# A change to a kernel

A Trainium2 kernel in raw Bass. Each change is traced through the code before it is run; then its result is given, and at the end why.

## The inputs

From the reference program:

~~~python
D_MODEL = 1024
BATCH = 1
SEQ = 512
DEPTH = 4
N_MIXERS = 3
N_A_LAYERS = (DEPTH + 2) // 3
N_B_LAYERS = (DEPTH + 1) // 3
N_C_LAYERS = DEPTH // 3
NORM_EPS = 1e-6
NEG_BIG = -1e30
LB_FLOOR = 1e-30
A_WIDTH = D_MODEL
A_HEAD_DIM = 128
A_HEADS = A_WIDTH // A_HEAD_DIM
A_CHUNK = 64
B_HEAD_DIM = 64
B_HEADS = D_MODEL // B_HEAD_DIM
B_WIDTH = B_HEADS * B_HEAD_DIM
DILATED_GROUPS = ((128, 1), (512, 4), (2048, 16))
B_N_GROUPS = len(DILATED_GROUPS)
ALIBI_MAX_EXP = 8.0
C_WIDTH = D_MODEL
C_CHUNK = 128
C_GROUPS = 8
C_GROUP_DIM = C_WIDTH // C_GROUPS
kernel_name = 'hybrid_hgrn2_dilated_gmlp'
_drawn_inputs = setup_inputs
def setup_inputs(seed: int = 0) -> dict:
    key = jax.random.key(seed)
    ks = jax.random.split(key, 16)
    nrm = jax.random.normal
    f32 = jnp.float32
    return {
        'x': nrm(ks[0], (BATCH, SEQ, D_MODEL), f32),
        'norm_w': 1.0 + 0.02 * nrm(ks[1], (DEPTH, D_MODEL), f32),
        'a_w_in': nrm(ks[2], (N_A_LAYERS, D_MODEL, 4 * A_WIDTH), f32) * D_MODEL ** -0.5,
        'a_lower_bounds': 0.1 * nrm(ks[3], (N_A_LAYERS, A_WIDTH), f32),
        'a_o_norm_w': 1.0 + 0.02 * nrm(ks[4], (N_A_LAYERS, A_HEAD_DIM), f32),
        'a_w_out': nrm(ks[5], (N_A_LAYERS, A_WIDTH, D_MODEL), f32) * A_WIDTH ** -0.5,
        'b_w_in': nrm(ks[6], (N_B_LAYERS, D_MODEL, (3 * B_N_GROUPS + 1) * B_WIDTH), f32) * D_MODEL ** -0.5,
        'b_q_norm_w': 1.0 + 0.02 * nrm(ks[7], (N_B_LAYERS, B_N_GROUPS, B_HEAD_DIM), f32),
        'b_k_norm_w': 1.0 + 0.02 * nrm(ks[8], (N_B_LAYERS, B_N_GROUPS, B_HEAD_DIM), f32),
        'b_w_out': nrm(ks[9], (N_B_LAYERS, B_WIDTH, D_MODEL), f32) * B_WIDTH ** -0.5,
        'c_w_in': nrm(ks[10], (N_C_LAYERS, D_MODEL, 3 * C_WIDTH), f32) * D_MODEL ** -0.5,
        'c_v_norm_w': 1.0 + 0.02 * nrm(ks[11], (N_C_LAYERS, C_WIDTH), f32),
        'c_v_norm_b': 0.02 * nrm(ks[12], (N_C_LAYERS, C_WIDTH), f32),
        'c_w_s': nrm(ks[13], (N_C_LAYERS, C_GROUPS, C_CHUNK, C_CHUNK), f32) * C_CHUNK ** -0.5,
        'c_b_s': 1.0 + 0.1 * nrm(ks[14], (N_C_LAYERS, C_GROUPS, C_CHUNK), f32),
        'c_w_out': nrm(ks[15], (N_C_LAYERS, C_WIDTH, D_MODEL), f32) * C_WIDTH ** -0.5,
    }
def setup_inputs(seed=0):
    import zlib
    import numpy as np
    out = dict(_drawn_inputs(seed))
    spreads = {}
    factors = {'a_lower_bounds': 8.0,
     'a_o_norm_w': 3.845,
     'b_q_norm_w': 8.0,
     'b_k_norm_w': 8.0,
     'c_v_norm_w': 8.0,
     'c_v_norm_b': 8.0}
    for name, (base, spread) in spreads.items():
        noise = np.random.default_rng([zlib.crc32(name.encode()), seed]).standard_normal(out[name].shape)
        drawn = base * np.exp(spread * noise) if base else spread * noise
        out[name] = __import__('jax').numpy.asarray(drawn.astype(out[name].dtype))
    for name, factor in factors.items():
        out[name] = (out[name] * factor).astype(out[name].dtype)
    return out
~~~

## The kernel

This version passes the check below. Parts that the changes do not touch are left out, as marked.

~~~python
from contextlib import ExitStack
import numpy as np
import concourse.bass as bass
from concourse import mybir
F32 = mybir.dt.float32
F32R = mybir.dt.float32r
U8 = mybir.dt.uint8
ALU = mybir.AluOpType
ACT = mybir.ActivationFunctionType
AX = mybir.AxisListType.X
P = 128
D = 1024
S = 512
KT = D // P
TT = S // P
HEADS = D // P
# ... lines 17 to 21 left out
A_PARTS = (1, 0, 2, 3)
B_PARTS = (0, 1, 3, 4, 5, 6, 7, 8, 2, 9)
A_CHUNKS, B_CHUNKS, OUT_CHUNKS = len(A_PARTS), len(B_PARTS), 8
# ... lines 25 to 33 left out
QUADS = (2, 8, 32)
G_STEPS = 2 + len(QUADS)
KEPT = 2 + 3 * len(QUADS)
# ... lines 37 to 39 left out
GELU_SCALE = 2 * (2 / np.pi) ** 0.5
# ... lines 41 to 48 left out
LAYER_IN = (HEADS * A_CHUNKS, HEADS * B_CHUNKS, C_V_CHUNKS + C_UG_CHUNKS, HEADS * A_CHUNKS)
IN0 = [sum(LAYER_IN[:n]) + OUT_CHUNKS * n for n in range(4)]
# ... lines 51 to 53 left out
def a_ring(par, c):
    return c // 2 * HALF + c % 2
def a_last_ring(par, c):
# ... lines 57 to 86 left out
    before = np.where(j >= i, j - i - P, MASKED)
# ... lines 88 to 96 left out
def build(nc, x, norm_w, a_w_in, a_lower_bounds, a_o_norm_w, a_w_out, b_w_in, b_q_norm_w, b_k_norm_w,
# ... lines 98 to 104 left out
    with ctx:
# ... lines 106 to 117 left out
        eps = sb("eps", [P, 1])
# ... lines 119 to 146 left out
        a_ss, at = carve(at, 3, TT)
# ... lines 148 to 192 left out
        scores2 = ctx.enter_context(nc.psum_tensor("scores2", [P, 2 * S], F32))
# ... lines 194 to 229 left out
        acc_ready = sem("acc_ready")
# ... lines 231 to 244 left out
        g_ready = sem("g_ready")
        sd_done = sem("sd_done")
# ... lines 247 to 254 left out
        rs_done = sem("rs_done")
        o_ready = sem("o_ready")
        sq_done = sem("sq_done")
        oms_done = sem("oms_done")
        oroot_done = sem("oroot_done")
        on_done = sem("on_done")
        oT_ready = sem("oT_ready")
# ... lines 262 to 323 left out
        def static(v):
            return isinstance(v, int)
# ... lines 326 to 338 left out
        def h_part(buf, n, t, half):
            ks = slice(half * 4, half * 4 + 4)
# ... lines 341 to 367 left out
        def _(sp):
# ... lines 369 to 379 left out
            def load_layer(n, w, parts):
                per = len(parts)
# ... lines 382 to 397 left out
            for n in range(layers):
# ... lines 399 to 408 left out
                if n == 2:
# ... lines 410 to 412 left out
                    sp.dma_start(c_bs, c_b_s[0:1].to_broadcast([P, HEADS, P])).then_inc(s_cvec, 16)
# ... lines 414 to 422 left out
        def _(pool):
# ... lines 424 to 434 left out
            def layer_a(idx):
                H0 = HEADS * idx
# ... lines 437 to 461 left out
        def _(pe):
# ... lines 463 to 492 left out
            def wide(n, k, tiles):
                pe.wait_ge(y_lo, KT * n + k + 1)
                if k == 0:
                    pe.wait_ge(lo_done, OUT0[n] + 4)
                for t in tiles:
                    last = token_step(wide_bank(n, t)[:], None, k, t)
                    if k == KT - 1:
                        last.then_inc(out_ready, 1)
# ... lines 501 to 511 left out
            def lead_in(n):
                if n:
                    transpose_x(n, 2)
                for c in range(2):
                    if n % 3 == 0:
# ... lines 517 to 519 left out
                        pe.wait_ge(lo_done, IN0[n] + c + 1)
# ... lines 521 to 533 left out
            def v_unit(n, p, t):
                u = 4 * p + t
                bank = v_bank(u)
                if p == 0:
                    pe.wait_ge(lo_done, IN0[n] + 2)
# ... lines 539 to 541 left out
                elif u >= 4:
# ... lines 543 to 545 left out
                last.then_inc(acc_ready, 1)
            def layer_a(n, idx):
                H0 = HEADS * idx
                def body(j, par, proj, mix, end):
                    i = j * 2 + par
                    h = i + (H0 - 1)
                    prev = 1 - par
                    later = not static(h) or h > H0
                    def turn_v():
                        pe.wait_ge(v_act, h + 1)
                        if later:
# ... lines 557 to 561 left out
                    def scores(g):
                        bank = score[g]
                        pe.wait_ge(qk_lo_done, h + 1)
                        if later:
                            if g == 0:
                                pe.wait_ge(st_step, h * 3)
                            pe.wait_ge(sd_done, h * KEPT)
                        cols, to = (slice(0, S), bank[:]) if g == 0 else (slice(S, S + 256), bank[:, 0:256])
                        nc.tensor.matmul(to, ones_sq, qk_hi[:, cols], start=True, stop=False)
                        last = nc.tensor.matmul(to, ones_sq, qk_lo[:, cols], start=False, stop=True)
                        last.then_inc(g_ready, 1)
                    def quad_scores(r):
# ... lines 574 to 580 stand in the diff
                            last = nc.tensor.matmul(scores2[:, t * 256:t * 256 + 192], a_k[:, prev, tile], of,
                                                    start=True, stop=True)
                        last.then_inc(g_ready, 1)
                    def turn_k():
                        pe.wait_ge(keys_moved, h * LEVELS + LEVELS)
                        if later:
                            pe.wait_ge(kT_done, h)
                        for t in range(TT - 1):
# ... lines 589 to 591 left out
                    def states():
                        pe.wait_ge(kT_done, h + 1)
                        pe.wait_ge(vT_done, h + 1)
                        pe.wait_ge(sd_done, h * KEPT + KEPT)
# ... lines 596 to 599 left out
                    def values():
                        pe.wait_ge(sd_done, h * KEPT + KEPT)
                        pe.wait_ge(st_step, h * 3 + 3)
                        if later:
# ... lines 604 to 610 left out
                        last.then_inc(o_ready, 1)
                    def turn_o():
# ... lines 613 to 617 left out
                        last.then_inc(oT_ready, 1)
                    def bank_free(c):
                        first = static(i) and i == 0
                        if c == 0 and not first:
                            pe.wait_ge(v_act, i + H0)
                        if c == 1 and not first:
                            pe.wait_ge(gate_done, i + H0)
                        if c == 2:
                            pe.wait_ge(f_act, i + (H0 + 1))
                        if c == 3:
                            pe.wait_ge(q_done, i + (H0 + 1))
                    last_proj = static(i) and i == HEADS - 1
                    def gate_bank(*ks):
                        for k in ks:
                            if k == 0:
                                pe.wait_ge(lo_done, chunk(IN0[n], len(A_PARTS), HEADS // 2 - 1, 1, 3) + 1)
                                pe.wait_ge(q_done, H0 + HEADS)
                            last = feature_step(acc[1][:], a_last_ring(1, 3), k)
                            if k < KT - 1:
# ... lines 637 to 648 stand in the diff
                    if mix and not proj:
# ... lines 650 to 668 stand in the diff
                    if mix:
                        for g in range(2):
                            steps[g] = [lambda g=g: scores(g)]
                        steps[1].append(turn_v)
                        for r, at in ((0, 4), (1, 11), (2, 17)):
                            steps[at] = [lambda r=r: quad_scores(r)]
# ... lines 675 to 680 stand in the diff
                        for k in (KT - 3, KT - 2):
                            steps[3].append(lambda k=k: wide(n, k, (2, 3)))
                    for ks in range(len(A_PARTS) * KT):
                        c, k = divmod(ks, KT)
                        if proj and static(i) and i == 0 and c < 2:
                            last = feature_step(acc[c][:, 256:S], a_ring(par, c), k, slice(256, S))
                            if k == KT - 1:
                                last.then_inc(acc_ready, 1)
                        elif proj and not (last_proj and c == 3):
                            if k == 0:
                                pe.wait_ge(lo_done, chunk(IN0[n], len(A_PARTS), j, par, c) + 1)
                                bank_free(c)
                            last = feature_step(acc[c % 2][:], a_ring(par, c), k)
                            if k == KT - 1:
                                last.then_inc(acc_ready, 1)
                        for step in steps.get(ks, ()):
                            step()
                iterations(pe, body, peeled=1)
            def layer_b(n):
                def body(j, par, proj, mix, end):
# ... lines 701 to 703 left out
                    later = not static(h) or h > 0
                    def turn_qk(b, h=h, later=later):
# ... lines 706 to 712 left out
                        elif later:
                            pe.wait_ge((w_copied, w_diff)[b], h)
                        for t in range(TT):
                            of = b_raw[:, g * 4 + t, part * P:(part + 1) * P] if b < 6 else b_vf[:, t * P:(t + 1) * P]
                            last = nc.tensor.transpose(turn[b % 2][:, t * P:(t + 1) * P], of, ident[:])
# ... lines 718 to 783 left out
                    def first_half(*ks):
                        for k in ks:
                            if k == 0:
                                pe.wait_ge(vf_done, h + 1)
                                pe.wait_ge(bgate_done, h + 1)
                            wide(n, k, (0, 1))
# ... lines 790 to 823 left out
                    steps = {}
# ... lines 825 to 867 left out
            def layer_c(n):
# ... lines 869 to 890 left out
                for p in range(LAYER_IN[n] // 2):
                    if p < 4:
                        pe.wait_ge(lo_done, IN0[n] + 2 * p + 2)
# ... lines 894 to 900 left out
                    for c in range(2):
                        pe.wait_ge(lo_done, IN0[n] + 2 * p + c + 1)
# ... lines 903 to 910 left out
                        last.then_inc(acc_ready, 1)
# ... lines 912 to 929 left out
        def _(act):
            def split_hi(slot, landed_at, ring, n):
                act.wait_ge(raw_landed[slot], landed_at)
                nc.scalar.activation(w_hi[:, ring], raw[:, slot], ACT.Copy).then_inc(hi_done, 1)
            def split_chunks(n0, per, j, par, chunks, ring):
                for c in chunks:
                    slot, at = landed(n0, per, j, par, c)
                    split_hi(slot, at, ring(par, c), None)
# ... lines 938 to 940 left out
            def split_out(n, chunks):
                for c in chunks:
                    at = OUT0[n] + c
                    split_hi(at % RAW, 16 * (at // RAW + 1), OUT_RING[c], None)
# ... lines 945 to 948 left out
            def square(n, t):
# ... lines 950 to 958 left out
                nc.scalar.activation(stat[:, 4 + t:5 + t], stat[:, t:t + 1], ACT.Sqrt, scale=1.0 / D,
                                     bias=eps[:]).then_inc(root_done, 1)
# ... lines 961 to 996 left out
            def split_y(n, k):
                act.wait_ge(y_done, KT * n + k + 1)
                nc.scalar.activation(op_hi[:, k], y[:, k], ACT.Copy).then_inc(y_hi, 1)
            def output_chunks(n):
                act.wait_ge(out_ready, OUT_UNITS * n + WIDE)
                split_out(n, (7,))
                if n + 1 < layers:
                    split_first(n + 1, (0, 1))
            def layer_a(n, idx):
                H0, A0, per = HEADS * idx, ACC0[n], len(A_PARTS)
                def body(j, par, proj, mix, end):
                    i = j * 2 + par
                    h = i + (H0 - 1)
                    later = not static(h) or h > H0
                    def gate_sigmoid():
                        act.wait_ge(acc_ready, i * 4 + A0)
# ... lines 1013 to 1015 left out
                    def freed_y(*ks):
                        for k in ks:
                            act.wait_ge(h_free, (KT - 1) * (2 * idx) + k + 1)
                            split_y(n, k)
                    if mix and proj:
                        gate_sigmoid()
                    if mix:
                        act.wait_ge(vT_ready, h + 1)
                        if later:
# ... lines 1025 to 1036 stand in the diff
                        if static(i) and i == 0:
                            if n:
                                act.wait_ge(out_ready, OUT_UNITS * n)
                        else:
                            act.wait_ge(acc_ready, i * 4 + A0)
                        ring = a_last_ring if static(i) and i == HEADS - 1 else a_ring
                        split_chunks(IN0[n], per, j, par, (2, 3), ring)
                        act.wait_ge(acc_ready, i * 4 + (A0 + 1))
                        if not (static(i) and i < 2):
                            act.wait_ge(g_ready, i * G_STEPS + G_STEPS * (H0 - 1))
                        if not (static(i) and i + H0 == 0):
# ... lines 1048 to 1064 stand in the diff
                            act.wait_ge(g_ready, i * G_STEPS + (G_STEPS * (H0 - 1) + 2))
                        nc.scalar.activation(qk_hi, a_qk, ACT.Copy).then_inc(qk_hi_done, 1)
                    if proj:
                        act.wait_ge(acc_ready, i * 4 + (A0 + 3))
# ... lines 1069 to 1085 stand in the diff
                def body(j, par, proj, mix, end):
                    i = j * 2 + par
                    h = i - 1
                    later = not static(h) or h > 0
                    prev = 1 - par
                    def qk_out(b, h=h, later=later):
                        act.wait_ge(qkT_ready, h * B_TURNS + (b + 1))
                        if later:
# ... lines 1094 to 1096 left out
                        of, to = turn[b % 2][:], b_qk[:, b]
                        if g == 0:
                            of, to = by_residue(turn[b % 2]), by_token(to)
                        nc.scalar.activation(to, of, ACT.Copy, scale=vec[:, col:col + 1]).then_inc(qkT_done, 1)
                    def v_out():
                        act.wait_ge(qkT_ready, h * B_TURNS + B_TURNS)
                        if later:
# ... lines 1104 to 1106 left out
                    def exps(w, units):
                        act.wait_ge(m_done, h * B_SLOTS + (w + 1))
                        if later:
                            act.wait_ge(l_done, h * B_SLOTS + (w + 1 - B_SLOTS))
                        for k in units:
                            u = 2 * w + k
                            for e in range(2):
                                p = b_s[w % 2][:, k, e, keys_from(u):]
                                nc.scalar.activation(p, p, ACT.Exp, bias=b_m[:, 2 * u + e:2 * u + e + 1],
                                                     accum_out=b_l[:, 2 * u + e:2 * u + e + 1]).then_inc(e_done, 1)
                    def p_out(w):
                        act.wait_ge(pT_ready, h * 8 + (2 * w + 1))
                        if w or later:
# ... lines 1120 to 1132 left out
                    def weight():
                        act.wait_ge(w_diff, h + 1)
                        nc.scalar.activation(b_w, b_w, ACT.Sigmoid, scale=-1.0).then_inc(w_sig, 1)
# ... lines 1136 to 1145 left out
                    def unit(u):
                        bank = acc[u % 2]
                        act.wait_ge(acc_ready, i * B_BANKS + (B0 + u + 1))
# ... lines 1149 to 1156 left out
                    def group0_v():
                        act.wait_ge(acc_ready, i * B_BANKS + (B0 + B_UNITS + 1))
# ... lines 1159 to 1161 left out
                    def gate():
                        act.wait_ge(acc_ready, i * B_BANKS + (B0 + B_UNITS + 2))
                        if not (static(i) and i < 2):
                            act.wait_ge(bg_done, i - 1)
                        nc.scalar.activation(by_token(b_g[:, par]), by_residue(acc[1]), ACT.Copy).then_inc(bgate_done, 1)
                    def roots():
# ... lines 1168 to 1170 left out
                        nc.scalar.activation(b_rs, b_ss, ACT.Sqrt, scale=1.0 / 64, bias=eps[:]).then_inc(broot_done, 1)
                    def chunks(cs, free):
                        if free is not None:
                            act.wait_ge(acc_ready, i * B_BANKS + (B0 + free))
                        split_chunks(IN0[n], per, j, par, cs, b_ring)
                    def freed_y(k):
                        act.wait_ge(h_free, KT + k)
                        split_y(n, k)
# ... lines 1179 to 1205 left out
                    def next_chunk(c):
                        act.wait_ge(acc_ready, i * B_BANKS + (B0 + 8))
# ... lines 1208 to 1212 left out
                    if proj:
# ... lines 1214 to 1226 left out
                        if static(i) and i == HEADS - 1:
                            plan.append((98.2, lambda: act.wait_ge(acc_ready, i * B_BANKS + (B0 + B_UNITS))))
# ... lines 1229 to 1254 left out
            def layer_c(n):
# ... lines 1256 to 1262 left out
                def gelu(u, bank, width):
# ... lines 1264 to 1267 left out
                    nc.scalar.activation(c_z[:, u % 2, 0:width], c_z[:, u % 2, 0:width], ACT.Sigmoid,
                                         scale=GELU_SCALE).then_inc(sig_done, 1)
                for p in range(LAYER_IN[n] // 2):
# ... lines 1271 to 1289 left out
                    if p == 4:
                        for t in range(TT):
                            act.wait_ge(cms_done, t + 1)
                            nc.scalar.activation(c_mv[:, t, 2:3], c_mv[:, t, 1:2], ACT.Sqrt,
                                                 bias=eps[:]).then_inc(croot_done, 1)
# ... lines 1295 to 1321 left out
        def _(dve):
# ... lines 1323 to 1328 left out
            def split_lo_out(n, c):
                split_lo((OUT0[n] + c) % RAW, OUT_RING[c], OUT0[n] + c)
            def split_lo_first(n, c):
                split_lo((IN0[n] + c) % RAW, first_ring(c), IN0[n] + c)
            def scale(n, t):
# ... lines 1334 to 1360 left out
            def split_y(n, k):
                dve.wait_ge(y_hi, KT * n + k + 1)
                nc.vector.tensor_tensor(op_lo[:, k], y[:, k], op_hi[:, k].bitcast(F32),
                                        ALU.subtract).then_inc(y_lo, 1)
            def residual(n):
                def add(u):
                    if u < WIDE:
                        t, cols, of = u, slice(0, 512), wide_bank(n, u)[:]
                    else:
                        b, t = NARROW[u - WIDE]
                        cols, of = slice(512 + b * 256, 768 + b * 256), acc[u % 2][:, 0:256]
                    dve.wait_ge(out_ready, OUT_UNITS * n + u + 1)
                    nc.vector.tensor_tensor(xt[:, t, cols], xt[:, t, cols], of, ALU.add).then_inc(x_new, 1)
# ... lines 1374 to 1392 left out
            def bounds():
                steps = [0]
                def step(ins):
                    steps[0] += 1
                    ins.then_inc(bound_step, 1)
                    dve.wait_ge(bound_step, steps[0])
# ... lines 1399 to 1418 left out
            def layer_a(n, idx):
                H0 = HEADS * idx
# ... lines 1421 to 1424 left out
                def body(j, par, proj, mix, end):
# ... lines 1426 to 1428 left out
                    later = not static(h) or h > H0
                    def gate():
                        dve.wait_ge(g_act, h + 1)
                        nc.vector.tensor_tensor(a_gate[:, prev], acc[1][:], a_sig[:, 1], ALU.mult).then_inc(gate_done, 1)
                    def forget():
                        dve.wait_ge(f_act, i + (H0 + 1))
# ... lines 1435 to 1437 left out
                        dve.wait_ge(kf_done, i + (H0 + 1))
                    def decays(which):
                        for s in which:
# ... lines 1441 to 1445 left out
                            dve.wait_ge(t_step, i * LEVELS + (LEVELS * H0 + s + 1))
                    def query():
                        dve.wait_ge(q_act, i + (H0 + 1))
                        nc.vector.tensor_tensor(a_q[:, par], acc[1][:], a_sig[:, 0], ALU.mult).then_inc(q_done, 1)
                    def products():
                        q, k = a_q[:, par], a_k[:, par]
                        dve.wait_ge(q_done, i + (H0 + 1))
                        if not (static(i) and i + H0 == 0):
                            dve.wait_ge(qk_lo_done, i + H0)
                        nc.vector.tensor_tensor(a_qk[:, 0:S], q, k, ALU.mult)
                        nc.vector.tensor_tensor(q, q, a_t[:, par, 0:S], ALU.mult).then_inc(qf_done, 1)
                    def pair_products():
                        q, k = a_q[:, par], a_k[:, par]
                        dve.wait_ge(qf_done, i + (H0 + 1))
# ... lines 1460 to 1462 left out
                    def split_products():
                        dve.wait_ge(qk_hi_done, i + (H0 + 1))
                        nc.vector.tensor_tensor(qk_lo, a_qk, qk_hi.bitcast(F32), ALU.subtract).then_inc(qk_lo_done, 1)
                    def taken(g):
                        dve.wait_ge(g_ready, h * G_STEPS + (g + 1))
                    def move_queries(n):
                        m = 1 << n
                        nb = S // (2 * m)
                        start = 2 * S - 2 * S // m
                        decay = a_t[:, prev, start:start + 2 * nb].rearrange("p (b u) -> p b u", u=2)[:, :, 0]
                        q = a_q[:, prev].rearrange("p (b u m) -> p b u m", u=2, m=m)[:, :, 1, :]
                        nc.vector.tensor_tensor(q, q, decay.unsqueeze(2).to_broadcast([P, nb, m]),
                                                ALU.mult).then_inc(queries_moved, 1)
                    def moved(n):
                        dve.wait_ge(queries_moved, h * LEVELS + n)
                    def kept(count):
                        dve.wait_ge(sd_done, h * KEPT + count)
                    def far_queries(r):
                        m = QUADS[r]
                        nb = S // (4 * m)
                        start = 2 * S - 2 * S // m
                        decay = a_t[:, prev, start:start + 4 * nb].rearrange("p (b u) -> p b u", u=4)
                        q = a_q[:, prev].rearrange("p (b u m) -> p b u m", u=4, m=m)
                        far = a_far[:, prev].rearrange("p (b u m) -> p b u m", u=4, m=m)
                        moved(2 * r + 1)
                        nc.vector.tensor_tensor(far[:, :, 2:4], q[:, :, 2:4],
                                                decay[:, :, 1:3].unsqueeze(3).to_broadcast([P, nb, 2, m]),
                                                ALU.mult).then_inc(far_done, 1)
                    def farthest_queries(r):
                        m = QUADS[r]
                        nb = S // (4 * m)
                        start = 2 * S - 2 * S // m
                        decay = a_t[:, prev, start:start + 4 * nb].rearrange("p (b u) -> p b u", u=4)
                        far = a_far[:, prev].rearrange("p (b u m) -> p b u m", u=4, m=m)
                        dve.wait_ge(far_done, h * 6 + 2 * r + 1)
                        nc.vector.tensor_tensor(far[:, :, 1], far[:, :, 3],
                                                decay[:, :, 1].unsqueeze(2).to_broadcast([P, nb, m]),
                                                ALU.mult).then_inc(far_done, 1)
                    def keep_own():
                        mask = a_mask[:, 0:P].unsqueeze(1).to_broadcast([P, TT, P])
                        nc.vector.copy_predicated(a_sd, mask, score[0].rearrange("p (t c) -> p t c", t=TT)).then_inc(sd_done, 1)
                    def keep_pairs():
                        to = a_sd.rearrange("p t (b u) -> p t b u", u=2)[:, :, :, 1]
                        mask = a_mask[:, P:P + 64].unsqueeze(1).to_broadcast([P, TT, 64])
                        nc.vector.copy_predicated(to, mask, score[1][:, 0:256].rearrange("p (t b) -> p t b", t=TT)).then_inc(sd_done, 1)
                    def keep_quad(r, back):
# ... lines 1509 to 1511 left out
                        of = scores2[:].rearrange("p (t c) -> p t c", c=256)[:, :, 0:192]
                        of = of.rearrange("p t (x b c) -> p t x b c", x=2, b=nb)
                        of = (of[:, :, 0], of[:, :, 1, :, m:], of[:, :, 1, :, 0:m])[back - 1]
                        at = P + 64 + QUAD_MASK * r + (0, 96, 160)[back - 1]
                        wide = 4 * m - back * m
                        mask = a_mask[:, at:at + nb * wide].rearrange("p (b c) -> p b c", b=nb)
                        nc.vector.copy_predicated(to, mask.unsqueeze(1).to_broadcast([P, TT, nb, wide]),
                                                  of).then_inc(sd_done, 1)
                    def carry():
                        dve.wait_ge(kv_ready, h + 1)
                        if later:
                            dve.wait_ge(o_ready, h)
                        nc.vector.tensor_copy(a_st[:, 0], score[0][:, 0:P]).then_inc(st_step, 1)
                        for t in (1, 2):
                            dve.wait_ge(st_step, h * 3 + t)
                            decay = a_t[:, prev, 2 * S - 8 + t:2 * S - 7 + t]
# ... lines 1528 to 1541 stand in the diff
                    def into_y():
# ... lines 1543 to 1549 stand in the diff
                        if later:
                            dve.wait_ge(o_ready, h)
                        taken(0)
                        far_queries(0)
                        keep_own()
                        taken(1)
# ... lines 1556 to 1570 stand in the diff
                            kept(2 + 3 * r)
                            move_queries(2 * r + 1)
                            keep_quad(r, 1)
                            moved(2 * r + 2)
                            kept(3 + 3 * r)
                            move_queries(2 * r + 2)
                            keep_quad(r, 2)
                            kept(4 + 3 * r)
                            if r + 1 < len(QUADS):
                                far_queries(r + 1)
# ... lines 1581 to 1593 stand in the diff
                            if r == 2:
                                if not mix:
                                    query()
# ... lines 1597 to 1607 stand in the diff
                    if proj:
                        pair_products()
                    if mix:
                        carry()
# ... lines 1612 to 1624 stand in the diff
                dve.wait_ge(s_dist, 16)
                def body(j, par, proj, mix, end):
                    i = j * 2 + par
                    h = i - 1
                    prev = 1 - par
                    later = not static(h) or h > 0
                    def unit(u):
                        bank = acc[u % 2]
                        dve.wait_ge(u_act, i * 12 + (u + 1))
                        if mix and u % 4 == 0:
# ... lines 1635 to 1648 left out
                    def bias(w):
                        stream = w // 2
                        to_s = b_s[w % 2]
                        if w > 1 or later:
                            dve.wait_ge(pT_ready, h * 8 + 2 * (w - 1))
                        for e in range(2):
                            dve.wait_ge(s_ready, h * 8 + (2 * w + e + 1))
                            for g in (1, 2) if stream else (0,):
# ... lines 1657 to 1659 left out
                                of = score[e][:].rearrange("p (k c) -> p k c", k=2)
                                if w == 0:
                                    nc.vector.scalar_tensor_tensor(to_s[:, 0, e, P:], dist[:, P:], ratio, of[:, 0, P:],
# ... lines 1663 to 1670 left out
                    def peak(w):
                        of = b_s[w % 2]
# ... lines 1673 to 1680 left out
                    def normalise(w):
                        of, p = slice(4 * w, 4 * w + 4), b_s[w % 2]
                        dve.wait_ge(e_done, h * 16 + (4 * w + 4))
                        nc.vector.reciprocal(b_rl[:, of], b_l[:, of]).then_inc(l_done, 1)
# ... lines 1685 to 1719 left out
                    def gate():
                        dve.wait_ge(sg_done, h + 1)
                        nc.vector.tensor_tensor(b_sg, b_sg, b_g[:, prev], ALU.mult).then_inc(bg_done, 1)
                    def into_y():
                        dve.wait_ge(mg_sub, h + 1)
                        dve.wait_ge(w_sig, h + 1)
                        nc.vector.tensor_tensor(b_d, b_d, b_w, ALU.mult).then_inc(mg_mul, 1)
                        dve.wait_ge(mg_mul, h + 1)
                        nc.vector.tensor_tensor(b_d, b_d, b_t, ALU.add).then_inc(mg_add, 1)
                        dve.wait_ge(mg_add, h + 1)
                        dve.wait_ge(bg_done, h + 1)
                        nc.vector.tensor_tensor(y[:, h], b_d, b_sg, ALU.mult).then_inc(y_done, 1)
# ... lines 1732 to 1920 left out
~~~

## The check

Each version is built for the chip and then run in the instruction-level simulator with its race detector on. The run must end, and the outputs must be finite and agree with the reference within bounds. A version can fail by a data race, a semaphore race, a deadlock, NaN or inf, wrong values, a read of memory that it has not written, or a refusal by the build. The simulator fills memory that was never written with NaN and refuses most reads of bytes that still belong to an earlier tile. The race detector takes semaphore waits and drains, with what follows from them, as order. Queue order serves between TensorE's matmuls and transposes, except in the row-tile case below; on another engine it does not order a compute instruction's write after an earlier compute instruction's read, whatever the distance. It also counts as data races, when nothing orders them, two engines on one PSUM bank and 32-partition quadrant, reads included; two matmuls from different row tiles of one tiling mode into one bank and quadrant; and two Pool instructions in which different Q7 cores both read or both write the same 16 partitions, the cores being counted from each operand's start partition. A wait on an engine's compute instruction covers its earlier compute instructions. Most reads of SBUF or PSUM bytes last written under another tensor's name are refused, padding included.

## Change 1, to the kernel above

~~~diff
--- before.py
+++ after.py
@@ -574,7 +574,7 @@
                         m = QUADS[r]
                         pe.wait_ge(far_done, h * 6 + 2 * r + 2)
                         pe.wait_ge(keys_moved, h * LEVELS + 2 * r + 1)
-                        pe.wait_ge(sd_done, h * KEPT + 2 + 3 * r)
+                        pe.wait_ge(sd_done, h * KEPT + (2 + 3 * r if r or proj else 0))
                         for t in range(TT):
                             tile = slice(t * P, (t + 1) * P)
                             of = a_qq[:, prev, :, tile].rearrange("p x (h c) -> p x h c", c=4 * m)[:, :, :, m:]
@@ -637,12 +637,16 @@
                                 last.then_inc(h_free, 1)
                             else:
                                 last.then_inc(acc_ready, 1)
-                    def first_half(*ks):
+                    def first_tile(*ks):
                         for k in ks:
                             if k == 0:
                                 pe.wait_ge(v_act, h + 1)
+                            wide(n, k, (0,))
+                    def second_tile(*ks):
+                        for k in ks:
+                            if k == 0:
                                 pe.wait_ge(gate_done, h + 1)
-                            wide(n, k, (0, 1))
+                            wide(n, k, (1,))
                     def second_half(*ks):
                         for k in ks:
                             wide(n, k, (2, 3))
@@ -650,19 +654,26 @@
                         scores(0)
                         scores(1)
                         turn_v()
+                        gate_bank(3, 4, 5, 6, 7)
+                        quad_scores(0)
+                        first_tile(0, 1)
+                        second_tile(0, 1)
+                        first_tile(2)
+                        quad_scores(1)
+                        second_tile(2)
                         turn_o()
-                        quad_scores(0)
-                        gate_bank(0, 1, 2, 3, 4)
-                        quad_scores(1)
-                        gate_bank(5, 6, 7)
+                        first_tile(3)
+                        second_tile(3)
                         quad_scores(2)
-                        first_half(0, 1)
+                        first_tile(4)
+                        second_tile(4)
                         turn_k()
-                        first_half(2, 3)
+                        first_tile(5)
+                        second_tile(5)
                         states()
-                        first_half(4, 5)
+                        first_tile(6)
+                        second_tile(6)
                         values()
-                        first_half(6)
                         second_half(0, 1, 2, 3, 4)
                         return
                     steps = {}
@@ -675,6 +686,9 @@
                         steps[21] = [turn_k]
                         steps[23] = [states]
                         steps[27] = [values]
+                    if last_proj:
+                        for k in range(3):
+                            steps[24 + k] = [lambda k=k: gate_bank(k)]
                     if end:
                         steps.setdefault(3, []).append(turn_o)
                     if end and not mix:
@@ -1025,12 +1039,19 @@
                             act.wait_ge(o_ready, h)
                         nc.scalar.activation(a_vt, turn[0][:].rearrange("p (t c) -> p t c", t=TT),
                                              ACT.Copy).then_inc(vT_done, 1)
+                    def root(of):
+                        act.wait_ge(oms_done, of + 1)
+                        if not static(of) or of > 0:
+                            act.wait_ge(rs_done, of)
+                        nc.scalar.activation(a_ss[:, 1], a_ss[:, 0], ACT.Sqrt, scale=1.0 / P,
+                                             bias=eps[:]).then_inc(oroot_done, 1)
+                    last_proj = static(i) and i == HEADS - 1
                     if mix and not proj:
-                        act.wait_ge(acc_ready, i * 4 + (A0 - 1))
-                        split_out(n, (2, 3))
-                        freed_y(0, 1, 2, 3, 4)
+                        freed_y(0)
+                        root(h - 1)
+                        freed_y(1, 2)
                         gate_sigmoid()
-                        freed_y(5, 6)
+                        freed_y(3, 4, 5, 6)
                         act.wait_ge(g_ready, h * G_STEPS + 2)
                         split_out(n, (4, 5, 6))
                     if proj:
@@ -1048,17 +1069,25 @@
                             act.wait_ge(kf_done, i + H0)
                         nc.scalar.activation(a_t[:, par, 0:S], acc[0][:], ACT.Sigmoid)
                         nc.scalar.activation(a_sig[:, 2], acc[0][:], ACT.Sigmoid, scale=-1.0).then_inc(f_act, 1)
+                        if last_proj:
+                            split_out(n, (0,))
                         act.wait_ge(acc_ready, i * 4 + (A0 + 2))
                         if not (static(i) and i + H0 == 0):
                             act.wait_ge(q_done, i + H0)
                         nc.scalar.activation(a_sig[:, 0], acc[1][:], ACT.Sigmoid).then_inc(q_act, 1)
-                        split_chunks(IN0[n], per, j if par == 0 else j + 1, 1 - par, (0, 1), a_ring)
+                        if last_proj:
+                            split_out(n, (1,))
+                        else:
+                            split_chunks(IN0[n], per, j if par == 0 else j + 1, 1 - par, (0, 1), a_ring)
                     if mix:
                         act.wait_ge(kT_ready, h + 1)
                         if later:
                             act.wait_ge(kv_ready, h)
                         nc.scalar.activation(a_kt, spare[:, 0:3 * P].rearrange("p (t c) -> p t c", t=3),
                                              ACT.Copy).then_inc(kT_done, 1)
+                    if last_proj:
+                        act.wait_ge(acc_ready, i * 4 + (A0 + 3))
+                        split_out(n, (2,))
                     if proj:
                         act.wait_ge(qk_done, i + (H0 + 1))
                         if not (static(i) and i < 1):
@@ -1069,17 +1098,16 @@
                         if not (static(i) and i < 2):
                             act.wait_ge(vT_ready, i + (H0 - 1))
                         nc.scalar.activation(a_v[:, par], acc[0][:], ACT.Copy).then_inc(v_act, 1)
+                    if last_proj:
+                        split_out(n, (3,))
                     if mix:
                         act.wait_ge(o_ready, h + 1)
                         if not static(h) or h > 0:
                             act.wait_ge(oms_done, h)
                         nc.scalar.activation(a_sq, obank[:].rearrange("p (t c) -> p t c", t=TT),
                                              ACT.Square).then_inc(sq_done, 1)
-                        act.wait_ge(oms_done, h + 1)
-                        if not static(h) or h > 0:
-                            act.wait_ge(rs_done, h)
-                        nc.scalar.activation(a_ss[:, 1], a_ss[:, 0], ACT.Sqrt, scale=1.0 / P,
-                                             bias=eps[:]).then_inc(oroot_done, 1)
+                        if not last_proj:
+                            root(h)
                 iterations(act, body, peeled=1)
             def layer_b(n):
                 B0, per = ACC0[n], len(B_PARTS)
@@ -1528,14 +1556,15 @@
                             nc.vector.scalar_tensor_tensor(a_st[:, t], a_st[:, t - 1], decay,
                                                            score[0][:, t * P:(t + 1) * P],
                                                            ALU.mult, ALU.add).then_inc(st_step, 1)
-                    def o_norm():
-                        dve.wait_ge(sq_done, h + 1)
+                    def o_squares(of):
+                        dve.wait_ge(sq_done, of + 1)
                         nc.vector.tensor_reduce(a_ss[:, 0], a_sq, AX, ALU.add).then_inc(oms_done, 1)
-                        dve.wait_ge(oroot_done, h + 1)
+                    def o_norm(of):
+                        dve.wait_ge(oroot_done, of + 1)
                         nc.vector.reciprocal(a_ss[:, 2], a_ss[:, 1]).then_inc(rs_done, 1)
-                        dve.wait_ge(rs_done, h + 1)
-                        if later:
-                            dve.wait_ge(oT_ready, h)
+                        dve.wait_ge(rs_done, of + 1)
+                        if not static(of) or of > H0:
+                            dve.wait_ge(oT_ready, of)
                         nc.vector.tensor_tensor(a_on, obank[:].rearrange("p (t c) -> p t c", t=TT),
                                                 a_ss[:, 2].unsqueeze(2).to_broadcast([P, TT, P]),
                                                 ALU.mult).then_inc(on_done, 1)
@@ -1543,7 +1572,26 @@
                         dve.wait_ge(oT_ready, h)
                         nc.vector.scalar_tensor_tensor(y[:, i - 2], turn[1][:], vec[:, 16 + idx:17 + idx],
                                                        a_gate[:, par], ALU.mult, ALU.mult).then_inc(y_done, 1)
-                    if mix:
+                    last_proj = static(i) and i == HEADS - 1
+                    ring = a_last_ring if last_proj else a_ring
+                    if mix and not proj:
+                        move_queries(0)
+                        far_queries(0)
+                        farthest_queries(0)
+                        o_squares(h - 1)
+                        split_lo_out(n, 2)
+                        split_lo_out(n, 3)
+                        split_y(n, 0)
+                        dve.wait_ge(o_ready, h)
+                        taken(0)
+                        keep_own()
+                        split_y(n, 1)
+                        taken(1)
+                        kept(1)
+                        keep_pairs()
+                        gate()
+                        split_y(n, 2)
+                    elif mix:
                         move_queries(0)
                         if static(h) and h == 0:
                             dve.wait_ge(s_mask, 16)
@@ -1556,15 +1604,11 @@
                         kept(1)
                         farthest_queries(0)
                         keep_pairs()
-                    if mix and proj:
                         gate()
-                    ring = a_last_ring if static(i) and i == HEADS - 1 else a_ring
                     if proj:
                         split_lo_chunk(IN0[n], len(A_PARTS), j, par, 2, ring)
-                    if end:
+                    if end and not (mix and not proj):
                         into_y()
-                    if mix and not proj:
-                        split_lo_out(n, 2)
                     for r in range(len(QUADS)):
                         if mix:
                             taken(2 + r)
@@ -1581,13 +1625,15 @@
                             elif proj:
                                 query()
                             else:
-                                split_y(n, 2)
+                                split_y(n, 5)
                             keep_quad(r, 3)
                             if r + 1 < len(QUADS):
                                 farthest_queries(r + 1)
                         if proj:
                             if r == 0:
                                 split_lo_chunk(IN0[n], len(A_PARTS), j, par, 3, ring)
+                                if last_proj:
+                                    split_lo_out(n, 0)
                             if r == 1:
                                 forget()
                                 decays((0, 1, 2))
@@ -1597,11 +1643,11 @@
                                 decays((3, 4))
                         if mix and not proj:
                             if r == 0:
-                                split_lo_out(n, 3)
+                                split_y(n, 3)
+                                o_norm(h - 1)
                             if r == 1:
-                                gate()
-                            for k in {0: (), 1: (0, 1), 2: (3, 4, 5, 6)}[r]:
-                                split_y(n, k)
+                                split_y(n, 4)
+                                into_y()
                     if proj:
                         products()
                         decays((5, 6))
@@ -1612,13 +1658,17 @@
                     if proj:
                         split_products()
                     if mix and not proj:
+                        split_y(n, 6)
                         for c in (4, 5, 6):
                             split_lo_out(n, c)
-                    if proj:
+                    if last_proj:
+                        split_lo_out(n, 1)
+                    elif proj:
                         for c in (0, 1):
                             split_lo_chunk(IN0[n], len(A_PARTS), j if par == 0 else j + 1, 1 - par, c, a_ring)
-                    if mix:
-                        o_norm()
+                    if mix and not last_proj:
+                        o_squares(h)
+                        o_norm(h)
                 iterations(dve, body, peeled=1)
             def layer_b(n):
                 B0 = ACC0[n]
~~~

### Trace

1. The hunks, in order.
 - PE `quad_scores`: the tail's `r == 0` wait on `sd_done` drops from `h*KEPT+2` to `h*KEPT`.
 - PE tail: `first_half` is split into `first_tile`/`second_tile`; `gate_bank(3..7)` moves ahead of the quads, and `turn_o` goes after `second_tile(2)`.
 - PE head 7: `gate_bank(0..2)` at steps 24 to 26, into `acc[1]`.
 - ACT: a `root(of)` helper; the tail runs `root(h - 1)`; output chunks 0 to 3 are split in body 7.
 - DVE: `o_norm` splits into `o_squares`/`o_norm(of)`. Head 6's norm (`h - 1` in the tail) moves from body 7 into the tail. Far queries, `gate`, `split_y`, `into_y` and `split_lo_out` are reordered.

2. Iterations for the first A layer, H0 = 0. Body 7 has `h = 6` with `mix` and `proj`. The tail has i = 8, h = 7, par 0, prev 1. A last body, i = 9, has `end` without `mix`. `last_proj` holds at i = 7 only.

3. Can the relaxed quad wait overwrite live scores? In the tail `quad_scores(0)` needs `far_done >= 44`, the first `keys_moved` of head 7, and `sd_done >= 77`. KEPT is 11, so 77 means that every `keep_quad` of head 6, the last readers of `scores2`, has finished. The old `+2` covered head 7's `keep_own` and `keep_pairs`, which read `score[0]` and `score[1]`. For `scores2` as such, 77 suffices.

4. That wait also stood after head 6's norm in DVE order, and `turn_o` stood ahead of it on PE. Now quads 0 and 1 run while `obank` still holds head 6's output. Does `obank` share a bank with anything written then? `scores` has no wait on the norm in the passing kernel, so `score[0]` and `score[1]` are unlikely homes. The definition of `obank`, and part of `turn_v` and `values`, are left out, so overlap with `scores2` or `turn[0]` cannot be decided. No printed line shows such an overlap; this stays the open risk.

5. `gate_bank(0)` at ks = 24 of body 7. It waits for `lo_done` of the last gate chunk and `q_done >= 8`. DVE splits that chunk at r = 0 and runs `query()` at r = 2, after `taken(4)`, which is quad 2 at ks = 17. `query` waits for `q_act`, and ACT gives that after chunk c = 1, done at ks = 15. Nothing there depends on ks >= 24. The projection skips c = 3, so `acc[1]` is idle, and steps 24, 25 and 26 had no entries. The group stays open over `scores` and `turn_v`, which write `score` and `turn`, and closes with `gate_bank(7)`.

6. Output chunks in body 7. Formerly `split_chunks` put chunks 0 and 1 in `a_ring` places 0 and 1; `split_out` uses `OUT_RING`. `OUT_RING` is left out, but the old bytes were read by `wide` as the output chunks, so those entries should agree. Place 0 is free after c = 0: `acc_ready` at `A0+1` precedes `f_act` and `split_out(n, (0,))`. Place 1 follows the `A0+2` wait. Chunks 2 and 3 follow `A0+3` at i = 7, which equals 28 + A0 + 3 = 8*4 + A0 - 1, the old wait. `hi_done` and `lo_done` keep the chunk order 0, 1, 2, ..., 6.

7. Does `split_lo_out(n, 0)` at r = 0 hang DVE? It needs ACT past `f_act`, thus c = 0 finished at ks = 7. PE's steps up to then are `scores`, `turn_v`, `turn_o` and quad 0, whose needs (`far_done`, `sd_done+2`) DVE gave before r = 0. No cycle.

8. Head 6's norm, semaphore by semaphore. At the end of body 7 ACT squares (`sq_done` 7, after `oms_done >= 6`) and omits `root`. DVE omits both halves. Tail: `o_squares(6)` waits for `sq_done >= 7` and gives `oms_done` 7. `root(6)` waits for `oms_done >= 7` and `rs_done >= 6`, and gives `oroot_done` 7. `o_norm(6)` waits for that and for `oT_ready >= 6`. At the end the tail does `o_squares(7)`, `root(7)`, `o_norm(7)`. The second square waits for `oms_done >= 7`, the second `o_squares` follows `oroot_done >= 7`, and `root(7)` waits for `rs_done >= 7`. No `a_ss` or `a_sq` value is overwritten early, and the counts match.

9. Tail deadlock walk. DVE: far queries, `o_squares`, low parts 2 and 3, then `split_y(0)`. ACT's `freed_y(0)` needs `h_free` from `gate_bank(0)`, already in body 7. `freed_y(1, 2)` needs banks 1 and 2, also there. `gate_sigmoid` needs `gate_bank(7)`, which follows only `scores` and `turn_v`. DVE `gate` follows, so `second_tile(0)` can start. r = 0 takes quad 0, then `split_y(3)` and `o_norm(6)`.

10. PE next: `first_tile(2)` needs `y_lo` of 3; quad 1 needs `sd_done` 77 + 5 and `farthest_queries(1)`, both from r = 0 before `o_norm`. `turn_o` follows `second_tile(2)`. DVE r = 1 takes quad 1, then `split_y(4)` and `into_y`, fed by `turn_o`. Quad 2 waits for `keep_quad(1, 3)`, `farthest_queries(2)` and `keys_moved`. `first_tile(5)` needs `split_y(5)`, in the `else` at r = 2.

11. `first_tile(6)` needs `y_lo` of 7. `split_y(6)` comes after `carry()`, which waits for `states()`, and PE issues `states` before `first_tile(6)`. ACT reaches `kT_done` only after `freed_y(6)`, which needs `into_y` of r = 1; that hangs on `turn_o`, ahead of `turn_k`. All seven `split_y` calls appear once, in order. The walk closes without a loop.

12. Hazards of the moves. `far_queries(0)` no longer waits for `taken(0)`, but `scores` reads `qk_hi` and `qk_lo`, not `a_q`. It waits `moved(1)` itself. `move_queries(1)` rewrites `a_q` after `taken(2)` and `kept(2)`, and the latter covers the earlier far reads on DVE. `keep_own` still follows `o_ready >= h`, so `values` of head 6 has read `a_sd`. `gate` writes `a_gate[:, 1]` while `into_y` reads `a_gate[:, 0]`.

13. `values` for head 7 overwrites `obank` while the norm of head 6 has moved later. PE issues it after `turn_o`, whose input `a_on` is `o_norm(6)`'s output; the wait line in `turn_o` is left out, but `into_y`'s `oT_ready` presupposes it. DVE's `carry`, needed through `st_step`, also comes after `o_norm(6)` in program order, and `values` waits for `st_step` of 24. That printed wait covers the earlier DVE read.

14. Banks of the tiles. `first_tile` starts after `v_act >= h+1`, `second_tile` after `gate_done >= h+1`, the same pair as before, now one each. From `bank_free`, `v_act` frees `acc[0]` and `gate_done` frees `acc[1]`. `wide_bank` is left out; tile 0 on `acc[0]` and tile 1 on `acc[1]` fit this split.

15. Weighing: every printed wait has its increment, and no cycle appears. The riskiest access is `quad_scores(0)` and `(1)` running before head 6's `obank` is consumed; only the unseen bank assignment could break it. For the rewrite of `obank`, `values`' `st_step` wait closes the order. The forecast is a pass.

Verdict before the run: it passes the check (chance of passing: 73 in 100).

### Result

The version failed with a data race.

~~~text
PsumBankConflict: PSUM bank conflict (core 0): DVE READ(scores2) and the earlier PE WRITE(scores2) both use PSUM bank 2, partitions 0-31, and nothing orders them: the earlier instruction is PE instruction #1114 and engine DVE is only synchronized with PE instructions through #1097.
Prior Instruction I-1945 :  PE Matmult out=[dt.float32@scores2_set+256:[[1024, 128], [1, 192]]] in=[dt.float32@scratch_set+1154:[[17008, 128], [512, 2], [8, 16], [1, 6]], dt.float32@scratch_set+2688:[[17008, 128], [1, 128]]] start_tensor_calc=True stop_tensor_calc=True tile_size=(128, 128) tile_position=(0, 0) 
Current Instruction I-11849 : DVE CopyPredicated wait:S[g_ready]>=36 out=[dt.float32@scratch_set+9216:[[17008, 128], [1, 512]]] in=[dt.uint8@a_mask_set:[[768, 128], [0, 4], [1, 128]], dt.float32@scores2_set:[[1024, 128], [1, 512]]]  update:S[sd_done]++1
~~~

## Trying a fix

DVE's CopyPredicated waits for `g_ready` 36, which is h * G_STEPS + 1 with h = 7, and its mask is the first P columns four times: the tail's `keep_own`. Its source, `score[0]`, is printed as the first 512 columns of `scores2`. The prior PE Matmult writes 192 columns at +256 from blocks of 8 with 6 kept: `quad_scores(0)`, m = 2, t = 1. `scores` and the quads thus share storage, contrary to step 3. The change's `if r or proj else 0` asks only for `sd_done` 77, head 6's total, so the quad may overwrite head 7's scores before `keep_own` takes them. A repair by the one wait ahead of the tiles must hold all four behind `keep_own` and `keep_pairs`, that is 79; `score[1]` likely lies in the second half. This PE wait does that without moving DVE work.

~~~diff
--- before.py
+++ after.py
@@ -575,5 +575,5 @@
                         pe.wait_ge(far_done, h * 6 + 2 * r + 2)
                         pe.wait_ge(keys_moved, h * LEVELS + 2 * r + 1)
-                        pe.wait_ge(sd_done, h * KEPT + (2 + 3 * r if r or proj else 0))
+                        pe.wait_ge(sd_done, h * KEPT + 2 + 3 * r)
                         for t in range(TT):
                             tile = slice(t * P, (t + 1) * P)
~~~

Waiting for 79 puts both reads before the quad's writes. The new risk is a deadlock, since DVE reaches `keep_pairs` only after `o_squares(6)` and `split_y` 0 and 1. Those need ACT's square of head 6, low parts 2 and 3, and `gate_bank` 0 and 1 from body 7; none needs a quad. `scores`, `turn_v` and `gate_bank(3)` to `gate_bank(7)` precede the quad on PE. What remains is a later fault in the reordered tail, hidden so far; a pass is likelier. Chance of passing: 77 in 100.

The patched version passed the check.

The run confirms that the restored wait orders the quad after `keep_own` and that the reordered tail ends with right values; the patched version was not run on a chip. The patch cures the fault. It gives up only the start of `quad_scores(0)` before head 7's `keep_pairs`; the other hunks stay, none tested alone. That `score[1]` lies in the second half was marked as a guess.

## Why change 1 failed

The deciding rule is the check's own: two engines on one PSUM bank and quadrant need an order. Before the change, the `+2` gave it. `taken(0)` covers only the score matmuls, not the quad.

The fault is not only the check's, for nothing keeps the quad and the read apart on a chip either: the Trainium skill's page "PSUM — Partial Sum Buffer" reports wrong reads and an error for two engines on one bank and quadrant at once, and a quad that lands first destroys the scores anyway.

The trace in hindsight. Step 3 worked out 77 correctly and noted that "The old `+2` covered head 7's `keep_own` and `keep_pairs`, which read `score[0]` and `score[1]`", then closed with "For `scores2` as such, 77 suffices". That assumed, without checking, that `score` and `scores2` are different banks.

The printed code pointed the other way. `scores2` is `[P, 2 * S]`, the room of two 512-column score banks. `scores` waits for `sd_done` of at least `h * KEPT`, which covers the previous head's `scores2` reads before it writes `score[g]`; the quad's old wait covered both `score` reads before it writes `scores2`. Waits in both directions fit one shared buffer, and the patched version keeps both.

Step 4 spent its suspicion on `obank`, and step 15 called the early quads the riskiest access but for `obank`'s sake, so the bank question was asked of the wrong name. Step 12 checked `keep_own` only for its write to `a_sd`, not for its source being overwritten. The deadlock walk of steps 9 to 11 held up: with the full wait restored, the tail still ended.

To carry over. When a change lowers a semaphore count before a PSUM write, name every read that the dropped increments covered and establish whether its source shares the written bank, using the buffer's size and the waits in the opposite direction, before calling it unrelated.
